# A change to a kernel

A Trainium2 kernel in Tile for eight cores. Each change is traced through the code before it is run; then its result is given, and at the end why.

## The inputs

From the reference program:

~~~python
D_MODEL = 1024
BATCH = 1
SEQ = 2048
DEPTH = 1
NORM_EPS = 1e-6
D_MIX = 2 * D_MODEL
GLA_HEADS = 4
GLA_DK = D_MODEL // (2 * GLA_HEADS)
GLA_DV = D_MODEL // GLA_HEADS
GLA_KEY = GLA_HEADS * GLA_DK
GLA_VAL = GLA_HEADS * GLA_DV
GLA_GATE_RANK = 16
GLA_TAU = 16.0
GLA_CHUNK = 64
SSD_INNER = D_MIX - GLA_VAL
SSD_HEAD_DIM = 64
SSD_HEADS = SSD_INNER // SSD_HEAD_DIM
SSD_GROUPS = 2
SSD_STATE = 128
SSD_CONV = 4
SSD_CHUNK = 128
SSD_CONV_DIM = SSD_INNER + 2 * SSD_GROUPS * SSD_STATE
PROJ_SIZES = (GLA_KEY, GLA_KEY, GLA_VAL, GLA_VAL, GLA_GATE_RANK,
              SSD_INNER, SSD_CONV_DIM, SSD_HEADS)
D_PROJ = sum(PROJ_SIZES)
PROJ_SPLITS = tuple(sum(PROJ_SIZES[:i + 1]) for i in range(len(PROJ_SIZES) - 1))
kernel_name = "hybrid_gla_ssd_parallel_heads"
_drawn_inputs = setup_float32
def setup_float32(seed: int = 0) -> dict:
    key = jax.random.key(0)
    ks = jax.random.split(key, 20)
    f32 = jnp.float32
    nrm = lambda k, shape, s: jax.random.normal(k, shape, f32) * s
    dt0 = jnp.exp(jax.random.uniform(ks[10], (DEPTH, SSD_HEADS), f32,
                                     np.log(1e-3).astype(np.float32), np.log(1e-1).astype(np.float32)))
    return {
        "x": nrm(ks[0], (BATCH, SEQ, D_MODEL), 1.0),
        "c": nrm(ks[1], (BATCH, D_MODEL), 1.0),
        "ada_w": nrm(ks[2], (DEPTH, D_MODEL, 3 * D_MODEL), D_MODEL ** -0.5),
        "ada_b": nrm(ks[3], (DEPTH, 3 * D_MODEL), 0.01),
        "pre_norm_w": 1.0 + nrm(ks[4], (DEPTH, D_MODEL), 0.1),
        "w_in": nrm(ks[5], (DEPTH, D_MODEL, D_PROJ), D_MODEL ** -0.5),
        "gla_gate_w2": nrm(ks[6], (DEPTH, GLA_GATE_RANK, GLA_KEY), GLA_GATE_RANK ** -0.5),
        "gla_gate_b": nrm(ks[7], (DEPTH, GLA_KEY), 0.1),
        "gla_norm_w": 1.0 + nrm(ks[8], (DEPTH, GLA_DV), 0.1),
        "conv_w": nrm(ks[9], (DEPTH, SSD_CONV, SSD_CONV_DIM), SSD_CONV ** -0.5),
        "conv_b": nrm(ks[11], (DEPTH, SSD_CONV_DIM), 0.01),
        "dt_bias": dt0 + jnp.log(-jnp.expm1(-dt0)),
        "a_log": jnp.log(jax.random.uniform(ks[12], (DEPTH, SSD_HEADS), f32, 1.0, 16.0)),
        "d_skip": 1.0 + nrm(ks[13], (DEPTH, SSD_HEADS), 0.1),
        "ssd_norm_w": 1.0 + nrm(ks[14], (DEPTH, SSD_INNER), 0.1),
        "w_out": nrm(ks[15], (DEPTH, D_MIX, D_MODEL), D_MIX ** -0.5),
        "post_norm_w": 1.0 + nrm(ks[16], (DEPTH, D_MODEL), 0.1),
    }
def setup_float32(seed=0):
    import zlib
    import numpy as np
    out = dict(_drawn_inputs(seed))
    spreads = {}
    factors = {'ada_b': 4.112, 'conv_b': 8.0, 'd_skip': 20.717}
    for name, (base, spread) in spreads.items():
        noise = np.random.default_rng([zlib.crc32(name.encode()), seed]).standard_normal(out[name].shape)
        drawn = base * np.exp(spread * noise) if base else spread * noise
        out[name] = __import__('jax').numpy.asarray(drawn.astype(out[name].dtype))
    for name, factor in factors.items():
        out[name] = (out[name] * factor).astype(out[name].dtype)
    return out
def setup_inputs():
    return {k: jnp.asarray(v).astype(jnp.bfloat16) for k, v in setup_float32(0).items()}
~~~

## The kernel

This version passes the check below. Lines that stand in the diff are not repeated here, as marked.

~~~python
# ... lines 1 to 3 stand in the diff
from concourse import mybir
BF = mybir.dt.bfloat16
F32 = mybir.dt.float32
ACT = mybir.ActivationFunctionType
OP = mybir.AluOpType
ALL = [list(range(8))]
R8 = ("core_a", "core_b", "hbm")
EPS = 1e-6
DM = 1024
C_Q, C_K, C_V, C_G, C_GL, C_Z, C_X, C_B, C_C, C_DT = 0, 512, 1024, 2048, 3072, 3088, 4112, 5136, 5392, 5648
def input_shard_spec():
    return {"ada_w": (None, None, R8), "ada_b": (None, R8)}
def kernel(tc, ins, outs):
    nc = tc.nc
    V, S, G, T, SY = nc.vector, nc.scalar, nc.gpsimd, nc.tensor, nc.sync
    out = outs[0][:, :, :]
    ins = {k: v[tuple(slice(None) for _ in v.shape)] for k, v in ins.items()}
    pid = nc.partition_id()
    tri = np.zeros((128, 4, 128), np.float32)
    tri[:, 0] = np.eye(128)
# ... lines 24 to 35 stand in the diff
        W2 = es.enter_context(tc.sbuf_pool(name="work", bufs=4))
        PA = es.enter_context(tc.psum_pool(name="pa", bufs=5))
        PB = es.enter_context(tc.psum_pool(name="pb", bufs=3))
        def sb(shape, dt, name, tag=None):
            return P.tile(shape, dt, name=name, tag=tag or name)
        def pa():
            return PA.tile([128, 512], F32, name="pa", tag="pa")
        def pb(dt=F32):
# ... lines 44 to 132 stand in the diff
        amine = sb([1, 384], F32, "amine")
        V.tensor_tensor(amine[:], pada[0:1, 0:384], adab[:], op=OP.add)
        aall = sb([8, 384], F32, "aall")
        with tc.collective(replica_groups=ALL, shared_outs=[aall[:]], sems=1) as cc:
# ... lines 137 to 176 stand in the diff
        for c in range(2):
            for k in range(8):
                o, i = hT[:, k, 4 + 128 * c:132 + 128 * c], pxt[c][:, 128 * k:128 * k + 128]
                if k % 2:
                    V.tensor_scalar(o, i, sc[:, 0, k:k + 1], sc[:, 1, k:k + 1], op0=OP.mult, op1=OP.add)
                else:
                    S.activation(o, i, ACT.Identity, scale=sc[:, 0, k:k + 1], bias=sc[:, 1, k:k + 1])
        th = sb([128, 8, 4], F32, "th")
        V.tensor_tensor(th[:], pxh[:], sc[:, 2, :].unsqueeze(2).to_broadcast([128, 8, 4]), op=OP.mult)
        V.tensor_tensor(hT[:, :, 0:4], th[:], sc[:, 3, :].unsqueeze(2).to_broadcast([128, 8, 4]), op=OP.add)
        def projT(o, w, j, m=128, lo=4):
            for k in range(8):
                T.matmul(o, w[:, k, j:j + m], hT[:, k, lo:260], start=(k == 0), stop=(k == 7))
        pg = pb()
        projT(pg[0:16, 0:256], w_gl, 0, 16)
        glT = sb([16, 256], BF, "glT")
        V.tensor_copy(glT[:], pg[0:16, 0:256])
        pd = pb()
        for c in range(2):
            for k in range(8):
                T.matmul(pd[:, 16 * c:16 * c + 16], hT[:, k, 4 + 128 * c:132 + 128 * c], w_dt[:, k, :], start=(k == 0), stop=(k == 7))
        zb = sb([128, 4, 256], F32, "zb", "ta")
        for hp in range(2):
            p = pa()
            for h2 in range(2):
                h = 2 * hp + h2
                T.matmul(p[:, 256 * h2:256 * h2 + 256], w2[:, 128 * h:128 * h + 128], glT[:], start=True, stop=True)
            for h2 in range(2):
                h = 2 * hp + h2
                V.tensor_scalar_add(zb[:, h, :], p[:, 256 * h2:256 * h2 + 256], pcol("gla_gate_b", h))
        zb2 = zb[:].rearrange("p h t -> p (h t)")
        az = sb([128, 1024], F32, "az", "tb")
        V.scalar_tensor_tensor(az[:], zb2, -1.0, zb2, op0=OP.mult, op1=OP.min)
        S.activation(az[:], az[:], ACT.Exp)
        S.activation(az[:], az[:], ACT.Ln, bias=1.0)
        V.scalar_tensor_tensor(az[:], zb2, 0.0, az[:], op0=OP.min, op1=OP.subtract)
        bc = sb([128, 8, 128], F32, "bc", "tc")
        V.tensor_tensor_scan(bc[:].rearrange("p a b -> p (a b)"), msk[:].rearrange("p a b -> p (a b)"), az[:], 0.0, op0=OP.mult, op1=OP.add)
        bm = sb([128, 8], F32, "bm")
        V.tensor_copy(bm[:], bc[:, :, 63])
        V.tensor_tensor(bc[:], bc[:], bm[:].unsqueeze(2).to_broadcast([128, 8, 128]), op=OP.subtract)
        eq = sb([128, 4, 256], F32, "eq")
        ek = sb([128, 4, 256], F32, "ek", "te")
        bc2 = bc[:].rearrange("p (h c) t -> p h (c t)", h=4)
        S.activation(eq[:], bc2, ACT.Exp, scale=1.0 / 16)
        S.activation(ek[:], bc2, ACT.Exp, scale=-1.0 / 16)
        fde = sb([128, 3, 8], F32, "fde")
        S.activation(fde[:, 0, :], bm[:], ACT.Exp, scale=1.0 / 16)
        S.activation(fde[:, 1, :], bc[:, :, 127], ACT.Exp, scale=1.0 / 16)
        V.tensor_tensor(fde[:, 2, :], fde[:, 0, :], fde[:, 1, :], op=OP.mult)
        fv = fde[:].rearrange("p x (h c) -> p x h c", c=2)
        mf = sb([128, 4, 4], F32, "mf")
        V.tensor_tensor(mf[:, 0, :], fv[:, 1, :, 0], fv[:, 0, :, 1], op=OP.mult)
        V.tensor_tensor(mf[:, 1, :], fv[:, 1, :, 0], fv[:, 2, :, 1], op=OP.mult)
        V.tensor_tensor(mf[:, 2, :], fv[:, 2, :, 0], fv[:, 0, :, 1], op=OP.mult)
        V.tensor_tensor(mf[:, 3, :], fv[:, 2, :, 0], fv[:, 2, :, 1], op=OP.mult)
        send = sb([128, 8, 264], BF, "send")
        V.memset(send[:], 0.0)
        dx = sb([128, 2, 16], F32, "dx")
        V.tensor_tensor(dx[:], pd[:, 0:32].rearrange("p (c h) -> p c h", c=2), dtb[:].unsqueeze(1).to_broadcast([128, 2, 16]), op=OP.add)
        da = sb([128, 2, 16], F32, "da")
        V.scalar_tensor_tensor(da[:], dx[:], -1.0, dx[:], op0=OP.mult, op1=OP.min)
        S.activation(da[:], da[:], ACT.Exp)
        S.activation(da[:], da[:], ACT.Ln, bias=1.0)
        dt = sb([128, 2, 16], F32, "dt")
        V.scalar_tensor_tensor(dt[:], dx[:], 0.0, da[:], op0=OP.max, op1=OP.add)
        A = sb([128, 16], F32, "A")
        S.activation(A[:], alog[:], ACT.Exp)
        af = sb([128, 2, 16], F32, "af")
        V.scalar_tensor_tensor(af[:], dt[:], -1.0, A[:].unsqueeze(1).to_broadcast([128, 2, 16]), op0=OP.mult, op1=OP.mult)
        ab = sb([128, 2, 16], BF, "ab")
        V.tensor_copy(ab[:], af[:])
        pe = pb()
        ab2 = ab[:].rearrange("p c h -> p (c h)")
        T.matmul(pe[:, 0:32], trils, ab2, start=True, stop=True)
        T.matmul(pe[:, 32:64], ones, ab2, start=True, stop=True)
        dec = sb([128, 2, 2, 16], F32, "dec")
        S.activation(dec[:].rearrange("p a c h -> p (a c h)"), pe[:, 0:64], ACT.Exp)
        wx = sb([128, 3, 16], F32, "wx")
        V.tensor_tensor(wx[:, 0:2, :], dt[:], dec[:, 0], op=OP.mult)
        V.tensor_tensor(wx[:, 2, :], wx[:, 0, :], dec[:, 1, 1], op=OP.mult)
        sd = sb([128, 8, 3], F32, "sd")
        V.tensor_copy(sd[:, :, 0:1].rearrange("p (h v) o -> p h (v o)", v=2), mf[:, 3, :].unsqueeze(2).to_broadcast([128, 4, 2]))
# ... lines 260 to 291 stand in the diff
            for c in range(2):
# ... lines 293 to 299 stand in the diff
                for h2 in range(2):
                    h = 2 * hp + h2
                    T.matmul(p[:, 256 * h2:256 * h2 + 256], kr[:, h, c, :], vr[:, c, 256 * h:256 * h + 256], start=True, stop=True)
                for h2 in range(2):
                    h = 2 * hp + h2
                    pp = p[:, 256 * h2:256 * h2 + 256]
                    if c == 0:
                        V.tensor_scalar_mul(kvf[:, h, :], pp, mf[:, 0, h:h + 1])
# ... lines 308 to 326 stand in the diff
            for g in range(2):
                T.transpose(p[:, (2 * c + g) * 128:(2 * c + g) * 128 + 128], xc[:, 8 + g, 128 * c:128 * c + 128], ident)
        S.copy(br[:].rearrange("p c g n -> p (c g n)"), p[:, 0:512])
        xrow = sb([128, 2, 1024], BF, "xrow")
        for c in range(2):
            p = pb(BF)
            for b in range(8):
                T.transpose(p[:, 128 * b:128 * b + 128], xc[:, b, 128 * c:128 * c + 128], ident)
            S.copy(xrow[:, c, :], p[:])
        xv = xrow[:].rearrange("p c (h d) -> p c h d", d=64)
        xe = sb([128, 3, 16, 64], BF, "xe", "tg")
        xd = sb([128, 2, 16, 64], BF, "xd")
        def bc64(a):
            return a.unsqueeze(2).to_broadcast([128, 16, 64])
# ... lines 341 to 347 stand in the diff
            T.matmul(p[:], br[:, 0, g, :], xe[:, 0, 8 * g:8 * g + 8, :].rearrange("p h d -> p (h d)"), start=True, stop=True)
            S.copy(st0[:, 8 * g:8 * g + 8, :].rearrange("p h d -> p (h d)"), p[:])
            p = pb()
# ... lines 351 to 357 stand in the diff
            cc.wait_inc(rs, inc, acquire=[recv[:]])
        rd = sb([128, 8, 3], F32, "rd")
# ... lines 360 to 376 stand in the diff
            cc.wait_inc(rs, inc, acquire=[sin[:]])
        qd = sb([128, 4, 256], BF, "qd")
        for hp in range(2):
            p = pa()
            for h2 in range(2):
                projT(p[:, 256 * h2:256 * h2 + 256], w_q, 128 * (2 * hp + h2))
            V.scalar_tensor_tensor(qd[:, 2 * hp:2 * hp + 2, :], p[:].rearrange("p (h t) -> p h t", h=2), 128.0 ** -0.5, eq[:, 2 * hp:2 * hp + 2, :], op0=OP.mult, op1=OP.mult)
        at = sb([128, 2, 4, 128], BF, "at")
        for c in range(2):
            p = pb()
# ... lines 387 to 394 stand in the diff
            for g in range(2):
                T.matmul(p[:, (2 * c + g) * 128:(2 * c + g) * 128 + 128], xc[:, 8 + g, 128 * c:128 * c + 128], xc[:, 10 + g, 128 * c:128 * c + 128], start=True, stop=True)
        V.tensor_tensor(cbm[:].rearrange("p c g t -> p (c g) t"), p[:].rearrange("p (x t) -> p x t", x=4), triu.unsqueeze(1).to_broadcast([128, 4, 128]), op=OP.mult)
        for c in range(2):
            for g in range(2):
                V.tensor_tensor(dm[:, c, 8 * g:8 * g + 8, :], dm[:, c, 8 * g:8 * g + 8, :], cbm[:, c, g, :].unsqueeze(1).to_broadcast([128, 8, 128]), op=OP.mult)
                V.tensor_tensor(eb[:, c, 8 * g:8 * g + 8, :], eb[:, c, 8 * g:8 * g + 8, :], xc[:, 10 + g, 128 * c:128 * c + 128].unsqueeze(1).to_broadcast([128, 8, 128]), op=OP.mult)
        gs = sb([128, 8, 256], BF, "gs", "ta")
        zs = sb([128, 8, 256], BF, "zs", "tb")
        for w, d in ((w_g, gs), (w_z, zs)):
            for b in range(4):
# ... lines 406 to 436 stand in the diff
                    h = 2 * hp + h2
                    sx = (s0, s1)[c]
                    for vb in range(2):
                        o = p[:, (2 * h2 + vb) * 128:(2 * h2 + vb) * 128 + 128]
                        T.matmul(o, vr[:, c, 256 * h + 128 * vb:256 * h + 128 * vb + 128], at[:, c, h, :], start=True, stop=False)
                        T.matmul(o, sx[:, h, vb, :], qd[:, h, cs], start=False, stop=True)
                sq = W2.tile([128, 512], BF, name="sq", tag="w1")
                S.activation(sq[:], p[:], ACT.Square)
                for h2 in range(2):
                    h = 2 * hp + h2
                    for vb in range(2):
                        T.matmul(ss_[:, 128 * h:128 * h + 128], ones, sq[:, (2 * h2 + vb) * 128:(2 * h2 + vb) * 128 + 128], start=(vb == 0), stop=(vb == 1))
                pv = p[:].rearrange("p (h v t) -> p h v t", h=2, v=2)
                gv = gs[:].rearrange("p (h v) t -> p h v t", v=2)
                for vb in range(2):
                    V.scalar_tensor_tensor(to[:, 2 * hp:2 * hp + 2, vb, :], pv[:, :, vb, :], pcol("gla_norm_w", vb), gv[:, 2 * hp:2 * hp + 2, vb, cs], op0=OP.mult, op1=OP.mult)
            rg = W2.tile([128, 4, 128], F32, name="rg", tag="rg", bufs=2)
            rsqrt(rg[:].rearrange("p h t -> p (h t)"), ss_[:], 1.0 / 256)
# ... lines 455 to 461 stand in the diff
                    for t2 in range(2):
                        h = 8 * g + 2 * b + t2
                        o = p[64 * t2:64 * t2 + 64, 128 * b:128 * b + 128]
                        sl = (sin[:, h // 2, 128 + 64 * t2:192 + 64 * t2], ssd1[:, h // 2, 64 * t2:64 * t2 + 64])[c]
                        T.matmul(o, xd[:, c, h, :], dm[:, c, h, :], start=True, stop=False)
                        T.matmul(o, sl, eb[:, c, h, :], start=False, stop=True)
                yt = W2.tile([128, 4, 128], BF, name="yt", tag="w1")
                for b in range(4):
                    V.scalar_tensor_tensor(yt[:, b, :], xc[:, 4 * g + b, cs], dcol[:, 4 * g + b:4 * g + b + 1], p[:, 128 * b:128 * b + 128], op0=OP.mult, op1=OP.add)
                V.tensor_tensor(y2[:, 4 * g:4 * g + 4, :], yt[:], zs[:, 4 * g:4 * g + 4, cs], op=OP.mult)
                sq = W2.tile([128, 512], BF, name="sq", tag="w1")
                S.activation(sq[:], y2[:, 4 * g:4 * g + 4, :].rearrange("p a t -> p (a t)"), ACT.Square)
                for b in range(4):
                    T.matmul(ss_[:, 128 * g:128 * g + 128], ones, sq[:, 128 * b:128 * b + 128], start=(b == 0), stop=(b == 3))
            rg = W2.tile([128, 2, 128], F32, name="rgs", tag="w1")
# ... lines 477 to 501 stand in the diff
                cc.wait_inc(rs, inc, acquire=[hd])
            ov = out[0].rearrange("(r c p) d -> c p r d", c=2, p=128)
            SY.dma_start(out=ov[c], in_=hd)
~~~

## The check

Each version is built for the chip and then run in the instruction-level simulator with its race detector on. The run must end, and the outputs must be finite and agree with the reference within bounds. A version can fail by a data race, a semaphore race, a deadlock, NaN or inf, wrong values, a read of memory that it has not written, or a refusal by the build. The simulator fills memory that was never written with NaN and refuses most reads of bytes that still belong to an earlier tile. Tile gives a tile its slot at its first write; tiles of one tag take their slots in the order in which the code first writes them, while other ready work may be reordered; a deadlock over slots is found when the kernel is built.

## Change 1, to the kernel above

~~~diff
--- before.py
+++ after.py
@@ -1,3 +1,4 @@
+import ml_dtypes
 import numpy as np
 import concourse.bass as bass
 import concourse.tile as tile
@@ -24,12 +25,15 @@
     tri[:, 1] = np.triu(np.ones((128, 128)))
     tri[:, 2] = np.tril(np.ones((128, 128)), -1)
     tri[:, 3] = 1.0
-    c_tri = nc.inline_tensor(tri.reshape(128, 512), name="c_tri")
+    c_tri = nc.inline_tensor(tri.reshape(128, 512).astype(ml_dtypes.bfloat16), name="c_tri")
+    sel = np.zeros((8, 4, 128), np.float32)
+    sel[:, 3, 0:8] = np.eye(8)
+    for i in range(3):
+        sel[5 + i, i, :] = 1.0
+    c_sel = nc.inline_tensor(sel.reshape(8, 512), name="c_sel")
     flg = np.ones((8, 128), np.float32)
     flg[0] = 0.0
     c_flag = nc.inline_tensor(flg, name="c_flag")
-    smask = np.ones((1024,), np.float32)
-    smask[::128] = 0.0
     from contextlib import ExitStack
     with ExitStack() as es:
         P = es.enter_context(tc.sbuf_pool(name="main", bufs=1))
@@ -44,89 +48,79 @@
             return PB.tile([128, 512 if dt == F32 else 1024], dt, name="pb", tag="pb")
         def dma(o, i):
             return SY.dma_start(out=o, in_=i)
-        prow = sb([96, 128], BF, "prow")
+        crow = sb([8, 128], BF, "crow")
+        dma(crow[:], ins["c"][0].rearrange("(b p) -> b p", p=128))
+        adaw = sb([128, 8, 384], BF, "adaw", "tg")
+        dma(adaw[:], ins["ada_w"][0].rearrange("(k p) n -> p k n", p=128))
+        cb = sb([128, 4, 128], BF, "cb")
+        S.dma_start(out=cb[:], in_=c_tri[:, :].rearrange("p (a b) -> p a b", a=4))
+        xr = sb([128, 2, DM], BF, "xr")
+        xh = W2.tile([4, DM], BF, name="xh", tag="w2", bufs=3)
+        S.dma_start(out=xr[:], in_=ins["x"][0, bass.ds(pid * 256, 256), :].rearrange("(c p) d -> p c d", p=128))
+        S.dma_start(out=xh[:], in_=ins["x"][0, bass.ds((pid * 256 + 2044) % 2048, 4), :])
+        adab = sb([1, 384], BF, "adab")
+        dma(adab[:], ins["ada_b"])
+        sels = sb([8, 4, 128], F32, "sels")
+        S.dma_start(out=sels[:], in_=c_sel[:, :].rearrange("p (a b) -> p a b", a=4))
+        flag = sb([128, 1], F32, "flag")
+        S.dma_start(out=flag[:], in_=c_flag[bass.ds(pid, 1), :].rearrange("a p -> p a"))
+        prow = sb([88, 128], BF, "prow")
         r = 0
         offs = {}
-        for nm, n in (("c", 8), ("pre_norm_w", 8), ("gla_gate_b", 4), ("gla_norm_w", 2), ("conv_w", 48), ("conv_b", 12), ("ssd_norm_w", 8)):
+        for nm, n in (("pre_norm_w", 8), ("conv_w", 48), ("conv_b", 12), ("gla_gate_b", 4), ("gla_norm_w", 2), ("ssd_norm_w", 8)):
             src = ins[nm][0]
             if nm == "conv_w":
                 src = src.rearrange("a (b p) -> (a b) p", p=128)
             else:
                 src = src.rearrange("(b p) -> b p", p=128)
-            SY.dma_start(out=prow[r:r + n, :], in_=src)
+            G.dma_start(out=prow[r:r + n, :], in_=src)
             offs[nm] = r
             r += n
         NR = r
-        adaw = sb([128, 8, 384], BF, "adaw", "tg")
-        dma(adaw[:], ins["ada_w"][0].rearrange("(k p) n -> p k n", p=128))
-        adab = sb([1, 384], BF, "adab")
-        dma(adab[:], ins["ada_b"])
-        xr = sb([128, 2, DM], BF, "xr")
-        xh = W2.tile([4, DM], BF, name="xh", tag="w2")
-        SY.dma_start(out=xr[:], in_=ins["x"][0, bass.ds(pid * 256, 256), :].rearrange("(c p) d -> p c d", p=128))
-        SY.dma_start(out=xh[:], in_=ins["x"][0, bass.ds((pid * 256 + 2044) % 2048, 4), :])
-        cons = W2.tile([128, 4, 128], F32, name="cons", tag="w2")
-        S.dma_start(out=cons[:], in_=c_tri[:, :].rearrange("p (a b) -> p a b", a=4))
-        flag = sb([128, 1], F32, "flag")
-        S.dma_start(out=flag[:], in_=c_flag[bass.ds(pid, 1), :].rearrange("a p -> p a"))
+        w2 = sb([16, 512], BF, "w2")
+        dma(w2[:], ins["gla_gate_w2"][0])
         dtb = sb([128, 16], BF, "dtb")
-        S.dma_start(out=dtb[:], in_=ins["dt_bias"].to_broadcast([128, 16]))
+        dma(dtb[:], ins["dt_bias"].to_broadcast([128, 16]))
         alog = sb([128, 16], BF, "alog")
-        S.dma_start(out=alog[:], in_=ins["a_log"].to_broadcast([128, 16]))
-        pnw = sb([128, DM], BF, "pnw")
-        S.dma_start(out=pnw[:], in_=ins["post_norm_w"].to_broadcast([128, DM]))
-        dcol = sb([128, 8], BF, "dcol")
-        dsk = ins["d_skip"].rearrange("a (b t) -> t (a b)", t=2)
-        for t2 in range(2):
-            S.dma_start(out=dcol[64 * t2:64 * t2 + 64, :], in_=dsk[t2:t2 + 1, :].to_broadcast([64, 8]))
-        w2 = sb([16, 512], BF, "w2")
-        S.dma_start(out=w2[:], in_=ins["gla_gate_w2"][0])
+        dma(alog[:], ins["a_log"].to_broadcast([128, 16]))
         win = ins["w_in"][0].rearrange("(k p) n -> p k n", p=128)
-        def wload(c0, n, name, tag=None):
-            t = sb([128, 8, n], BF, name, tag)
-            dma(t[:], win[:, :, c0:c0 + n])
-            return t
-        w_gl = wload(C_GL, 16, "w_gl")
-        w_dt = wload(C_DT, 16, "w_dt")
-        w_k = wload(C_K, 512, "w_k")
-        w_v = [wload(C_V + 512 * i, 512, f"w_v{i}") for i in range(2)]
-        w_b = wload(C_B, 256, "w_b")
-        w_x = [wload(C_X + 512 * i, 512, f"w_x{i}") for i in range(2)]
-        w_q = wload(C_Q, 512, "w_q")
-        w_c = wload(C_C, 256, "w_c")
-        w_g = [wload(C_G + 512 * i, 512, f"w_g{i}") for i in range(2)]
-        w_z = [wload(C_Z + 512 * i, 512, f"w_z{i}", ("w_k", "w_v0")[i]) for i in range(2)]
-        w_o = []
-        for i in range(4):
-            t = sb([128, 4, DM], BF, f"w_o{i}", ("w_v1", "w_x0", "w_x1", "w_q")[i])
-            dma(t[:], ins["w_out"][0].rearrange("(k p) n -> p k n", p=128)[:, 4 * i:4 * i + 4, :])
-            w_o.append(t)
-        cb = sb([128, 4, 128], BF, "cb")
-        V.tensor_copy(cb[:], cons[:])
-        id8 = sb([8, 8], F32, "id8")
-        V.tensor_copy(id8[:], cons[0:8, 0, 0:8])
+        wout = ins["w_out"][0].rearrange("(k p) n -> p k n", p=128)
+        def wload(t, c0, n, o=0):
+            dma(t[:, :, o:o + n], win[:, :, c0:c0 + n])
+        w_gl = sb([128, 8, 16], BF, "w_gl")
+        w_dt = sb([128, 8, 16], BF, "w_dt")
+        w_v = sb([128, 8, 1024], BF, "w_v")
+        w_x = sb([128, 8, 1024], BF, "w_x")
+        w_b = sb([128, 8, 256], BF, "w_b")
+        w_c = sb([128, 8, 256], BF, "w_c")
+        w_k = sb([128, 8, 512], BF, "w_k")
+        w_q = sb([128, 8, 512], BF, "w_q")
+        w_g = sb([128, 8, 1024], BF, "w_g")
+        wload(w_gl, C_GL, 16)
+        wload(w_dt, C_DT, 16)
+        wload(w_v, C_V, 512)
+        wload(w_b, C_B, 256)
         ident, triu, trils, ones = (cb[:, i, :] for i in range(4))
+        id8 = sels[:, 3, 0:8]
         epsd = sb([128, 1], F32, "epsd")
         V.memset(epsd[:], EPS)
-        msk = W2.tile([128, 8, 128], BF, name="msk", tag="w2")
+        msk = W2.tile([128, 8, 128], BF, name="msk", tag="w2", bufs=3)
         V.memset(msk[:], 1.0)
         V.memset(msk[:, :, 0:1], 0.0)
         S.preload_act_table_set("natural_log_exp_and_others")
         def rsqrt(o, i, scale):
             S.activation(o, i, ACT.Ln, bias=epsd[0:i.shape[0], :], scale=scale)
             S.activation(o, o, ACT.Exp, scale=-0.5)
-        pt = pb(BF)
-        T.transpose(pt[:, 0:NR], prow[0:NR, :], ident[0:NR, 0:NR])
-        par = sb([128, NR], F32, "par")
-        V.tensor_copy(par[:], pt[:, 0:NR])
-        def pcol(nm, i):
-            return par[:, offs[nm] + i:offs[nm] + i + 1]
+        pc = pb(BF)
+        T.transpose(pc[:, 0:8], crow[:], ident[0:8, 0:8])
+        ccol = sb([128, 8], F32, "ccol")
+        V.tensor_copy(ccol[:], pc[:, 0:8])
         ce = sb([128, 8], F32, "ce")
-        S.activation(ce[:], par[:, 0:8], ACT.Exp, scale=-1.0)
+        S.activation(ce[:], ccol[:], ACT.Exp, scale=-1.0)
         V.tensor_scalar_add(ce[:], ce[:], 1.0)
         V.reciprocal(ce[:], ce[:])
         cact = sb([128, 8], BF, "cact")
-        V.tensor_tensor(cact[:], ce[:], par[:, 0:8], op=OP.mult)
+        V.tensor_tensor(cact[:], ce[:], ccol[:], op=OP.mult)
         pada = pb()
         for k in range(8):
             T.matmul(pada[0:1, 0:384], cact[:, k:k + 1], adaw[:, k, :], start=(k == 0), stop=(k == 7))
@@ -137,40 +131,75 @@
             (rs,) = cc.sems
             inc = cc.remote_dma_broadcast_einops(aall[:], amine[:], remote_sem=rs, repeat="R p f -> S (R p) f")
             cc.wait_inc(rs, inc, acquire=[aall[:]])
-        agd = nc.dram_tensor("agd", [8, 384], F32)
-        S.dma_start(out=agd[:, :], in_=aall[:])
+        V.tensor_copy(w_v[0:1, 0, 512:513], aall[0:1, 0:1])
+        wload(w_v, C_V + 512, 512, 512)
+        wload(w_x, C_X, 512)
+        wload(w_x, C_X + 512, 512, 512)
+        wload(w_k, C_K, 512)
+        wload(w_q, C_Q, 512)
+        wload(w_c, C_C, 256)
+        wload(w_g, C_G, 512)
+        wload(w_g, C_G + 512, 512, 512)
+        dcol = sb([128, 8], BF, "dcol")
+        dsk = ins["d_skip"].rearrange("a (b t) -> t (a b)", t=2)
+        for t2 in range(2):
+            dma(dcol[64 * t2:64 * t2 + 64, :], dsk[t2:t2 + 1, :].to_broadcast([64, 8]))
+        pnw = sb([128, DM], BF, "pnw")
+        dma(pnw[:], ins["post_norm_w"].to_broadcast([128, DM]))
+        w_z = sb([128, 8, 1024], BF, "w_z", "w_v")
+        wload(w_z, C_Z, 512)
+        wload(w_z, C_Z + 512, 512, 512)
+        w_o = []
+        for i, (tag, n) in enumerate((("w_x", 8), ("w_k", 4), ("w_q", 4))):
+            t = sb([128, n, DM], BF, f"w_o{i}", tag)
+            for j in range(0, n, 4):
+                b = len(w_o)
+                dma(t[:, j:j + 4, :], wout[:, b:b + 4, :])
+                w_o += [(t, j + q) for q in range(4)]
+        def wo(b):
+            t, j = w_o[b]
+            return t[:, j, :]
         ss = sb([128, 3], F32, "ss")
         V.memset(ss[:], 1.0)
-        junk = W2.tile([128, DM], BF, name="junk", tag="w2")
-        for c in range(2):
-            junk = W2.tile([128, DM], BF, name="junk", tag="w2")
+        junk = W2.tile([128, DM], BF, name="junk", tag="w2", bufs=3)
+        for c in range(2):
+            junk = W2.tile([128, DM], BF, name="junk", tag="w2", bufs=3)
             S.activation(junk[:], xr[:, c, :], ACT.Square, accum_out=ss[:, c:c + 1])
-        junk = W2.tile([128, DM], BF, name="junk", tag="w2")
+        junk = W2.tile([128, DM], BF, name="junk", tag="w2", bufs=3)
         S.activation(junk[0:4, :], xh[:], ACT.Square, accum_out=ss[0:4, 2:3])
         rst = sb([128, 3], F32, "rst")
         rsqrt(rst[:], ss[:], 1.0 / DM)
         xn = sb([128, 2, DM], BF, "xn", "td")
-        xhn = W2.tile([4, DM], BF, name="xhn", tag="w2")
+        xhn = W2.tile([4, DM], BF, name="xhn", tag="w2", bufs=3)
         for c in range(2):
             V.tensor_scalar_mul(xn[:, c, :], xr[:, c, :], rst[:, c:c + 1])
         V.tensor_scalar_mul(xhn[:], xh[:], rst[0:4, 2:3])
         pxt = []
         for c in range(2):
-            p = pa().bitcast(BF) if False else PA.tile([128, 1024], BF, name="pa", tag="pa")
+            p = PA.tile([128, 1024], BF, name="pa", tag="pa")
             for k in range(8):
                 T.transpose(p[:, 128 * k:128 * k + 128], xn[:, c, 128 * k:128 * k + 128], ident)
             pxt.append(p)
         pxh = PA.tile([128, 8, 4], BF, name="pa", tag="pa")
         for k in range(8):
             T.transpose(pxh[:, k, :], xhn[:, 128 * k:128 * k + 128], ident[0:4, 0:4])
+        pt = pb(BF)
+        T.transpose(pt[:, 0:NR], prow[0:NR, :], ident[0:NR, 0:NR])
+        par = sb([128, NR], F32, "par")
+        V.tensor_copy(par[:], pt[:, 0:NR])
+        def pcol(nm, i):
+            return par[:, offs[nm] + i:offs[nm] + i + 1]
+        diag = sb([128, 48, 128], BF, "diag", "th")
+        for i in range(48):
+            V.tensor_scalar_mul(diag[:, i, :], ident, pcol("conv_w", i))
         pst = pb()
         for j in range(3):
-            T.transpose(pst[:, 8 * j:8 * j + 8], aall[:, 128 * j:128 * j + 128], id8[:])
+            T.transpose(pst[:, 8 * j:8 * j + 8], aall[:, 128 * j:128 * j + 128], id8)
         sc = sb([128, 4, 8], F32, "sc")
         ad = sb([128, 8, 3], F32, "ad")
         V.tensor_copy(ad[:].rearrange("p r j -> p j r"), pst[:, 0:24].rearrange("p (j r) -> p j r", j=3))
         adv = ad[:].rearrange("p r j -> p (r j)")
-        V.scalar_tensor_tensor(sc[:, 0, :], adv[:, 8:16], 1.0, par[:, 8:16], op0=OP.add, op1=OP.mult)
+        V.scalar_tensor_tensor(sc[:, 0, :], adv[:, 8:16], 1.0, par[:, 0:8], op0=OP.add, op1=OP.mult)
         V.tensor_copy(sc[:, 1, :], adv[:, 0:8])
         V.tensor_scalar_mul(sc[:, 2:4, :], sc[:, 0:2, :], flag[:])
         hT = sb([128, 8, 260], BF, "hT")
@@ -260,32 +289,51 @@
         V.tensor_tensor(sd[:, :, 1:3], dec[:, 1, 0].rearrange("p (s t) -> p s t", t=2), dec[:, 1, 1].rearrange("p (s t) -> p s t", t=2), op=OP.mult)
         V.tensor_copy(send[:, :, 256:259], sd[:])
         V.tensor_tensor(send[:, :, 259:262], sd[:], send[:, :, 256:259], op=OP.subtract)
-        ua = sb([128, 2, 16, 128], BF, "ua", "th")
-        for c in range(2):
-            for h in range(16):
-                G.tensor_scalar_mul(ua[:, c, h, :], triu, af[:, c, h:h + 1])
+        vr = sb([128, 2, 1024], BF, "vr")
+        for c in range(2):
+            for i in range(2):
+                p = pa()
+                for k in range(8):
+                    T.matmul(p[:], hT[:, k, 4 + 128 * c:132 + 128 * c], w_v[:, k, 512 * i:512 * i + 512], start=(k == 0), stop=(k == 7))
+                S.copy(vr[:, c, 512 * i:512 * i + 512], p[:])
         dm = sb([128, 2, 16, 128], BF, "dm")
         eb = sb([128, 2, 16, 128], BF, "eb")
         for c in range(2):
             for h4 in range(4):
-                u = ua[:, c, 4 * h4:4 * h4 + 4, :].rearrange("p h t -> p (h t)")
+                ua = W2.tile([128, 4, 128], BF, name="ua", tag="ua", bufs=2)
+                for h in range(4):
+                    V.tensor_scalar_mul(ua[:, h, :], triu, af[:, c, 4 * h4 + h:4 * h4 + h + 1])
+                u = ua[:].rearrange("p h t -> p (h t)")
                 for lhs, dst in ((trils, dm), (ones, eb)):
-                    p = pa()
+                    p = pb()
                     T.matmul(p[:], lhs, u, start=True, stop=True)
                     S.activation(dst[:, c, 4 * h4:4 * h4 + 4, :].rearrange("p h t -> p (h t)"), p[:], ACT.Exp)
+        xc = sb([128, 12, 256], BF, "xc")
+        def conv(w, j0, blk0, n):
+            for b2 in range(0, n, 2):
+                po = pb()
+                for i2 in range(2):
+                    b = b2 + i2
+                    blk = blk0 + b
+                    p = pa()
+                    projT(p[:, 0:260], w, j0 + 128 * b, lo=0)
+                    pr = W2.tile([128, 260], BF, name="pr", tag="pr")
+                    if i2:
+                        V.tensor_copy(pr[:], p[:, 0:260])
+                    else:
+                        S.copy(pr[:], p[:, 0:260])
+                    o = po[:, 256 * i2:256 * i2 + 256]
+                    for i in range(4):
+                        T.matmul(o, diag[:, 12 * i + blk, :], pr[:, 1 + i:257 + i], start=(i == 0), stop=(i == 3))
+                    S.activation(xc[:, blk, :], o, ACT.Silu, bias=pcol("conv_b", blk))
+        conv(w_b, 0, 8, 2)
+        conv(w_x, 0, 0, 8)
         kd = sb([128, 4, 256], BF, "kd")
         for hp in range(2):
             p = pa()
             for h2 in range(2):
                 projT(p[:, 256 * h2:256 * h2 + 256], w_k, 128 * (2 * hp + h2))
             V.tensor_tensor(kd[:, 2 * hp:2 * hp + 2, :], p[:].rearrange("p (h t) -> p h t", h=2), ek[:, 2 * hp:2 * hp + 2, :], op=OP.mult)
-        vr = sb([128, 2, 1024], BF, "vr")
-        for c in range(2):
-            for i in range(2):
-                p = pa()
-                for k in range(8):
-                    T.matmul(p[:], hT[:, k, 4 + 128 * c:132 + 128 * c], w_v[i][:, k, :], start=(k == 0), stop=(k == 7))
-                S.copy(vr[:, c, 512 * i:512 * i + 512], p[:])
         kr = sb([128, 4, 2, 128], BF, "kr")
         p = pb(BF)
         for h in range(4):
@@ -293,7 +341,7 @@
                 T.transpose(p[:, (2 * h + c) * 128:(2 * h + c) * 128 + 128], kd[:, h, 128 * c:128 * c + 128], ident)
         V.tensor_copy(kr[:].rearrange("p h c k -> p (h c k)"), p[:])
         kvf = sb([128, 4, 256], F32, "kvf", "td")
-        tmp = sb([128, 4, 256], F32, "tmp", "tf")
+        tmp = sb([128, 4, 256], F32, "tmp", "ta")
         for c in range(2):
             for hp in range(2):
                 p = pb()
@@ -308,19 +356,6 @@
                         V.tensor_scalar_mul(tmp[:, h, :], pp, mf[:, 1, h:h + 1])
                     else:
                         V.scalar_tensor_tensor(send[:, 2 * h:2 * h + 2, 0:128], pp.rearrange("p (v x) -> p v x", v=2), fv[:, 1, h, 1:2], tmp[:, h, :].rearrange("p (v x) -> p v x", v=2), op0=OP.mult, op1=OP.add)
-        xc = sb([128, 12, 256], BF, "xc")
-        def conv(w, j, blk):
-            p = pa()
-            projT(p[:, 0:260], w, j, lo=0)
-            acc = W2.tile([128, 256], F32, name="acc", tag="w1")
-            V.tensor_scalar(acc[:], p[:, 1:257], pcol("conv_w", blk), pcol("conv_b", blk), op0=OP.mult, op1=OP.add)
-            for i in range(1, 4):
-                V.scalar_tensor_tensor(acc[:], p[:, 1 + i:257 + i], pcol("conv_w", 12 * i + blk), acc[:], op0=OP.mult, op1=OP.add)
-            S.activation(xc[:, blk, :], acc[:], ACT.Silu)
-        for g in range(2):
-            conv(w_b, 128 * g, 8 + g)
-        for b in range(8):
-            conv(w_x[b // 4], 128 * (b % 4), b)
         br = sb([128, 2, 2, 128], BF, "br")
         p = pb(BF)
         for c in range(2):
@@ -341,7 +376,7 @@
         for i, c in ((0, 0), (2, 0), (1, 1)):
             V.tensor_tensor(xe[:, i], xv[:, c], bc64(wx[:, i, :]), op=OP.mult)
         for c in range(2):
-            G.tensor_tensor(xd[:, c], xv[:, c], bc64(dt[:, c, :]), op=OP.mult)
+            V.tensor_tensor(xd[:, c], xv[:, c], bc64(dt[:, c, :]), op=OP.mult)
         st0 = sb([128, 16, 64], F32, "st0")
         for g in range(2):
             p = pb()
@@ -351,7 +386,7 @@
             T.matmul(p[:], br[:, 0, g, :], xe[:, 2, 8 * g:8 * g + 8, :].rearrange("p h d -> p (h d)"), start=True, stop=False)
             T.matmul(p[:], br[:, 1, g, :], xe[:, 1, 8 * g:8 * g + 8, :].rearrange("p h d -> p (h d)"), start=False, stop=True)
             S.copy(send[:, 4 * g:4 * g + 4, 128:256], p[:].rearrange("p (s x) -> p s x", s=4))
-        recv = sb([128, 8, 264], BF, "recv")
+        recv = sb([128, 8, 264], BF, "recv", "tc")
         with tc.collective(replica_groups=ALL, shared_outs=[recv[:]], sems=1) as cc:
             (rs,) = cc.sems
             inc = cc.remote_dma_broadcast_einops(recv[:], send[:], remote_sem=rs, rearrange="R p S f -> S p R f")
@@ -360,17 +395,15 @@
         V.tensor_tensor(rd[:], recv[:, :, 256:259], recv[:, :, 259:262], op=OP.add)
         back = sb([128, 8, 256], BF, "back", "te")
         V.memset(back[:, 0, :], 0.0)
-        prev = W2.tile([128, 256], F32, name="sp", tag="w1")
-        V.memset(prev[:], 0.0)
-        for i in range(7):
+        V.tensor_copy(back[:, 1, :], recv[:, 0, 0:256])
+        prev = recv[:, 0, 0:256]
+        for i in range(1, 7):
             cur = W2.tile([128, 256], F32, name="sp", tag="w1")
-            V.scalar_tensor_tensor(cur[:, 0:128], prev[:, 0:128], rd[:, i, 0:1], recv[:, i, 0:128], op0=OP.mult, op1=OP.add)
-            for t2 in range(2):
-                lo = 128 + 64 * t2
-                V.scalar_tensor_tensor(cur[:, lo:lo + 64], prev[:, lo:lo + 64], rd[:, i, 1 + t2:2 + t2], recv[:, i, lo:lo + 64], op0=OP.mult, op1=OP.add)
+            for j, lo, hi in ((0, 0, 128), (1, 128, 192), (2, 192, 256)):
+                V.scalar_tensor_tensor(cur[:, lo:hi], prev[:, lo:hi], rd[:, i, j:j + 1], recv[:, i, lo:hi], op0=OP.mult, op1=OP.add)
             S.copy(back[:, i + 1, :], cur[:])
             prev = cur
-        sin = sb([128, 8, 256], BF, "sin", "tc")
+        sin = sb([128, 8, 256], BF, "sin", "send")
         with tc.collective(replica_groups=ALL, shared_outs=[sin[:]], sems=1) as cc:
             (rs,) = cc.sems
             inc = cc.remote_dma_broadcast_einops(sin[:], back[:], remote_sem=rs, rearrange="R p S f -> S p R f")
@@ -387,8 +420,7 @@
             for h in range(4):
                 T.matmul(p[:, 128 * h:128 * h + 128], kd[:, h, 128 * c:128 * c + 128], qd[:, h, 128 * c:128 * c + 128], start=True, stop=True)
             V.tensor_tensor(at[:, c], p[:].rearrange("p (h t) -> p h t", h=4), triu.unsqueeze(1).to_broadcast([128, 4, 128]), op=OP.mult)
-        for g in range(2):
-            conv(w_c, 128 * g, 10 + g)
+        conv(w_c, 0, 10, 2)
         cbm = sb([128, 2, 2, 128], BF, "cbm")
         p = pb()
         for c in range(2):
@@ -406,31 +438,36 @@
                 p = pa()
                 for b2 in range(2):
                     j = 2 * b + b2
-                    projT(p[:, 256 * b2:256 * b2 + 256], w[j // 4], 128 * (j % 4))
+                    projT(p[:, 256 * b2:256 * b2 + 256], w, 128 * j)
                 S.activation(d[:, 2 * b:2 * b + 2, :].rearrange("p a t -> p (a t)"), p[:], ACT.Silu)
         for i in range(8):
-            V.tensor_scalar_mul(w_o[2 + i // 4][:, i % 4, :], w_o[2 + i // 4][:, i % 4, :], pcol("ssd_norm_w", i))
+            V.tensor_scalar_mul(wo(8 + i), wo(8 + i), pcol("ssd_norm_w", i))
         gbc = sb([128, DM], F32, "gbc", "tg")
-        SY.dma_start(out=gbc[:], in_=agd[:, :].rearrange("(o r) f -> o (r f)", o=1)[:, 2048:3072].to_broadcast([128, DM]))
-        G.tensor_tensor(gbc[:], gbc[:], pnw[:], op=OP.mult)
+        for c0, pieces in ((0, ((0, 128, 384), (1, 0, 256))), (512, ((1, 256, 384), (2, 0, 384)))):
+            p = pb()
+            o = 0
+            for i, lo, hi in pieces:
+                T.matmul(p[:, o:o + hi - lo], sels[:, i, :], aall[:, lo:hi], start=True, stop=True)
+                o += hi - lo
+            V.tensor_tensor(gbc[:, c0:c0 + 512], p[:], pnw[:, c0:c0 + 512], op=OP.mult)
         s0 = sb([128, 4, 2, 128], BF, "s0", "kr")
         s1 = sb([128, 4, 2, 128], BF, "s1", "eq")
         for h in range(4):
             si = sin[:, 2 * h:2 * h + 2, 0:128]
             V.tensor_scalar_mul(s0[:, h], si, fv[:, 0, h, 0:1])
             V.scalar_tensor_tensor(s1[:, h], si, mf[:, 2, h:h + 1], kvf[:, h, :].rearrange("p (v x) -> p v x", v=2), op0=OP.mult, op1=OP.add)
-        t1 = sb([128, 16, 64], F32, "t1", "tf")
+        t1 = sb([128, 16, 64], F32, "t1", "te")
         sv = sin[:, :, 128:256].rearrange("p s (t d) -> p s t d", d=64)
         for t2 in range(2):
             V.tensor_tensor(t1[:].rearrange("p (s t) d -> p s t d", t=2)[:, :, t2, :], sv[:, :, t2, :], dec[:, 1, 0].rearrange("p (s t) -> p s t", t=2)[:, :, t2].unsqueeze(2).to_broadcast([128, 8, 64]), op=OP.mult)
         ssd1 = sb([128, 8, 128], BF, "ssd1", "xrow")
         V.tensor_tensor(ssd1[:].rearrange("p s x -> p (s x)"), t1[:].rearrange("p h d -> p (h d)"), st0[:].rearrange("p h d -> p (h d)"), op=OP.add)
         mixT = sb([128, 16, 256], BF, "mixT", "th")
-        hout = nc.dram_tensor("hout", [2, 128, 8, DM], BF)
+        og = [sb([128, 8, DM], BF, f"og{i}", ("w_g", "w_v")[i]) for i in range(2)]
         for c in range(2):
             cs = slice(128 * c, 128 * c + 128)
             ss_ = pb()
-            to = W2.tile([128, 4, 2, 128], BF, name="to", tag="w2")
+            to = W2.tile([128, 4, 2, 128], BF, name="to", tag="w2", bufs=3)
             for hp in range(2):
                 p = pa()
                 for h2 in range(2):
@@ -455,7 +492,7 @@
             for h in range(4):
                 V.tensor_tensor(mixT[:, 2 * h:2 * h + 2, cs], to[:, h], rg[:, h, :].unsqueeze(1).to_broadcast([128, 2, 128]), op=OP.mult)
             ss_ = pb()
-            y2 = W2.tile([128, 8, 128], BF, name="y2", tag="w2")
+            y2 = W2.tile([128, 8, 128], BF, name="y2", tag="w2", bufs=3)
             for g in range(2):
                 p = pa()
                 for b in range(4):
@@ -477,25 +514,27 @@
             rsqrt(rg[:].rearrange("p h t -> p (h t)"), ss_[:, 0:256], 1.0 / 512)
             for g in range(2):
                 V.tensor_tensor(mixT[:, 8 + 4 * g:12 + 4 * g, cs], y2[:, 4 * g:4 * g + 4, :], rg[:, g, :].unsqueeze(1).to_broadcast([128, 4, 128]), op=OP.mult)
+        for c in range(2):
+            cs = slice(128 * c, 128 * c + 128)
             fs = W2.tile([128, 2], F32, name="fs", tag="fs")
             pos = []
             for i in range(2):
                 p = pa()
                 for b in range(16):
-                    T.matmul(p[:], mixT[:, b, cs], w_o[b // 4][:, b % 4, 512 * i:512 * i + 512], start=(b == 0), stop=(b == 15))
+                    T.matmul(p[:], mixT[:, b, cs], wo(b)[:, 512 * i:512 * i + 512], start=(b == 0), stop=(b == 15))
                 sq = W2.tile([128, 512], BF, name="sq", tag="w1")
                 S.activation(sq[:], p[:], ACT.Square, accum_out=fs[:, i:i + 1])
                 pos.append(p)
             fr = W2.tile([128, 1], F32, name="fr", tag="fr")
             V.tensor_tensor(fr[:], fs[:, 0:1], fs[:, 1:2], op=OP.add)
             rsqrt(fr[:], fr[:], 1.0 / DM)
-            ob = W2.tile([128, DM], BF, name="ob", tag="w2")
+            ob = W2.tile([128, DM], BF, name="ob", tag="w2", bufs=3)
             for i in range(2):
                 sl = slice(512 * i, 512 * i + 512)
                 res = W2.tile([128, 512], F32, name="res", tag="rg", bufs=2)
                 V.scalar_tensor_tensor(res[:], pos[i][:], fr[:], gbc[:, sl], op0=OP.mult, op1=OP.mult)
                 V.tensor_tensor(ob[:, sl], res[:], xr[:, c, sl], op=OP.add)
-            hd = hout[c]
+            hd = og[c][:]
             with tc.collective(replica_groups=ALL, shared_outs=[hd], sems=1) as cc:
                 (rs,) = cc.sems
                 inc = cc.remote_dma_broadcast_einops(hd, ob[:], remote_sem=rs, repeat="R p f -> S p R f")
~~~

### Trace

1. Hunks in order.
 - Constants: `c_tri` is stored as bf16; new `c_sel` [8,512] F32; `smask` dropped.
 - Loads: `crow`, `cb`, `sels`, `prow` [88,128] on the gpsimd queue; weights become whole tiles `w_v`, `w_x`, `w_g`; tag `w2` gets `bufs=3`.
 - After the first collective: a one-element copy into `w_v`, later loads, `w_z` on tag `w_v`, `w_o*` on tags `w_x`, `w_k`, `w_q`; `agd` goes.
 - Norm part: `pt` and `par` move down; new `diag` [128,48,128] BF on tag `th`; `id8` is a slice of `sels`.
 - Middle: `vr` moves up; `ua` becomes a work tile; `conv` runs on the tensor engine; `tmp` on `ta`; `xd` moves to vector.
 - Exchange: `recv` on `tc`, `sin` on `send`; the recurrence starts at `recv[:, 0]`.
 - Tail: `gbc` by matmul, `t1` on `te`, `og` on `w_g`/`w_v`, output loop split from the mix loop.

2. Parameter offsets. The new order gives pre_norm_w 0, conv_w 8, conv_b 56, gla_gate_b 68, gla_norm_w 72, ssd_norm_w 74, and `NR` = 82, within 88 rows. `par[:, 0:8]` in the `sc` line is pre_norm_w, and `ccol` replaces the old `par[:, 0:8]`. `dma(crow[:], ...)` writes those eight rows before the transpose. Indices agree.

3. Does `bufs=3` on `w2` starve? The first writes are `xh`, `msk`, junk c=0, junk c=1, the last junk, `xhn`; the `junk` made before the loop is never written. `xh` and `msk` hold two slots for a while. The junks have no later reader, so they pass through the third in turn, and `xhn` follows them. `xh` ends at the write of `xhn`. No cycle, given a free-slot pool as in the old four-slot order, which also had `xh` live past junk c=1.

4. The added `V.tensor_copy(w_v[0:1, 0, 512:513], aall[0:1, 0:1])` is overwritten by `wload(w_v, C_V + 512, 512, 512)`, which waits on it. It is a delay only; the data under the `vr` matmuls is complete.

5. Weight tags. `w_z` waits for the `w_v` readers, which are the `vr` matmuls; these need `hT` and `w_v` only. `w_o0` waits for `conv(w_x...)`, `w_o1` for `kd`, `w_o2` for `qd`. Sizes match: 8·1024·2 = 16384 bytes, 4·1024·2 = 8192 bytes. None of these readers needs `w_z` or `w_o`, so these tags alone form no loop.

6. Tag `th` carries `diag`. Which other tiles share it, and in what order are they first written? `mixT` names it outright. The helper is `return P.tile(shape, dt, name=name, tag=tag or name)`, so a tile without a tag takes its name as its tag. The unchanged line `th = sb([128, 8, 4], F32, "th")` therefore also belongs to tag `th`. The pool is `tc.sbuf_pool(name="main", bufs=1)`: one slot.
 First writes in code order are now:
 - `V.tensor_scalar_mul(diag[:, i, :], ident, pcol("conv_w", i))`, i = 0..47, placed before `pst`;
 - `V.tensor_tensor(th[:], pxh[:], ...)`, after the `hT` activations;
 - `mixT`.
 Before the change the order was `th`, `ua`, `mixT`, where `th` was finished after one use.

7. Can `diag` give up the slot before `th` needs it? Its readers are `T.matmul(o, diag[:, 12 * i + blk, :], pr[:, 1 + i:257 + i], ...)` in `conv`. The first trip is `conv(w_b, 0, 8, 2)` with b = 0, blk = 8, i = 0, which reads `pr[:, 1:257]`. A middle trip is `conv(w_x, 0, 0, 8)`, and the last is `conv(w_c, 0, 10, 2)`, b = 1, blk = 11, i = 3. `pr` is copied from `p[:, 0:260]`, filled by `projT(p[:, 0:260], w, j0 + 128 * b, lo=0)`, whose moving operand is `hT[:, k, 0:260]`. That takes in columns 0 to 3. Their writer is `V.tensor_tensor(hT[:, :, 0:4], th[:], ...)`, which reads `th`.
 So `th` needs the slot of `diag`; `diag` is released after the conv matmuls; those need `pr`, then `hT[:, :, 0:4]`, then `th`. The loop is closed, with no second slot. Could `th` go first through reordering? Tiles of one tag are first written in code order, and `diag` stands first. The cycle cannot be broken on any schedule.

8. Remaining places. `gbc`: 2048 = 5·384 + 128, so row 5 gives 128:384, row 6 all, row 7 all. The pieces are 256 + 256 and 128 + 384, and `sel[5 + i, i, :]` picks the rows. Each half is one 512-column bank, and all operands are F32. Values agree.

9. `conv` arithmetic: taps `pr[:, 1 + i:257 + i]` end at column 260, the same shifts as the old vector code, and `diag` is symmetric, so the transposed stationary operand does no harm. The two halves of `po` share a bank, but group 0 ends and is read by the `Silu` activation before group 1's first matmul. The Trainium skill's PSUM page says `first_mm` clears written-bits, not data; group 0 is complete by then, so its values are intact.

10. Recurrence: with zero start, state 0 equals `recv[:, 0]`; `range(1, 7)` fills `back` slots 2 to 7, and slots 0 and 1 are set apart. `tmp` follows `zb` on `ta`, and `t1` follows `back` on `te`. `sin` over `send` and `t1` over `back` rest on the source side of the broadcasts being tracked. The printed lines do not show that, and it lies after the cycle anyway.

11. Weighing. The cycle over the single `th` slot is certain and is met while the kernel is built, before any data moves. The reuse of broadcast sources is only possible and comes later. The forecast is a deadlock over slots: `th` waits for `diag`, and `diag` waits on matmuls that need `th`.

Verdict before the run: it deadlocks (chance of passing: 3 in 100).

### Result

The version deadlocked.

~~~text
concourse.bass_interp.DeadlockException: Deadlock detected!
Tile th_336 (needed by I-337, InstTensorTensor from kernel.py::214) is waiting for a slot of tag 'th' (without tag= or offset=, a tile's tag is its name) of pool 'main' (bufs=1); all of that tag's slots are held by diag_260.
Tile back_858 (needed by I-859, InstMemset from kernel.py::397) is waiting for a slot of tag 'te' of pool 'main' (bufs=1); all of that tag's slots are held by ek_389.
Tile w_o0_205 (needed by I-206, InstDMACopy from kernel.py::50) is waiting for a slot of tag 'w_x' of pool 'main' (bufs=1); all of that tag's slots are held by w_x_145.
Tile w_o1_208 (needed by I-209, InstDMACopy from kernel.py::50) is waiting for a slot of tag 'w_k' of pool 'main' (bufs=1); all of that tag's slots are held by w_k_148.
Tile w_o2_210 (needed by I-211, InstDMACopy from kernel.py::50) is waiting for a slot of tag 'w_q' of pool 'main' (bufs=1); all of that tag's slots are held by w_q_149.
If the tiles on a line above must be live at the same time, raise bufs= for their tag or give some of them another tag.
Core 0, ins I-338, InstTensorTensor from kernel.py::215 deadlocked waiting for instruction I-337, InstTensorTensor from kernel.py::214 to complete in instruction I-338
Core 0, ins I-564, InstMatmult from kernel.py::218 deadlocked waiting for instruction I-338, InstTensorTensor from kernel.py::215 to complete in instruction I-564
Core 0, ins I-565, InstMatmult from kernel.py::218 deadlocked waiting for instruction I-338, InstTensorTensor from kernel.py::215 to complete in instruction I-565
Core 0, ins I-565, InstMatmult from kernel.py::218 deadlocked waiting for instruction I-564, InstMatmult from kernel.py::218 to start in instruction I-565
Core 0, ins I-566, InstMatmult from kernel.py::218 deadlocked waiting for instruction I-565, InstMatmult from kernel.py::218 to start in instruction I-566
Core 0, ins I-568, InstMatmult from kernel.py::218 deadlocked waiting for instruction I-567, InstMatmu
~~~

## Trying a fix

Steps 6 and 7 found it: `th_336` (I-337, line 214) waits for the one slot of tag 'th', held by `diag_260`; I-338 and the matmuls from I-564 follow. `th` needs a slot outside that tag; tag `da` has one of equal size, used only later.

~~~diff
--- before.py
+++ after.py
@@ -211,5 +211,5 @@
                 else:
                     S.activation(o, i, ACT.Identity, scale=sc[:, 0, k:k + 1], bias=sc[:, 1, k:k + 1])
-        th = sb([128, 8, 4], F32, "th")
+        th = sb([128, 8, 4], F32, "th", "da")
         V.tensor_tensor(th[:], pxh[:], sc[:, 2, :].unsqueeze(2).to_broadcast([128, 8, 4]), op=OP.mult)
         V.tensor_tensor(hT[:, :, 0:4], th[:], sc[:, 3, :].unsqueeze(2).to_broadcast([128, 8, 4]), op=OP.add)
~~~

`th` no longer waits for `diag`; `da` waits only for the add into `hT[:, :, 0:4]`, which does not need `da`. Both tiles take 128 bytes per partition, so the space total stays. The waits on `te`, `w_x`, `w_k` and `w_q` end once the convolutions and projections run. What the deadlock hid is still untested: `sin` over `send`, SBUF receivers `og`, and bf16 rounding in `pr`. A pass is likely. Chance of passing: 80 in 100.

The patched version passed the check.

The pass confirms that moving `th` to tag `da` ends the deadlock and that nothing it hid fails the check: `sin` over `send`, SBUF receivers `og` and bf16 `pr` all stay in place; the patched version was not run on a chip. The patch cures the fault and keeps the whole change. It gives up only the freedom to write `da` before the add that reads `th`.

## Why change 1 failed

The deciding rule is that a tile without `tag=` or `offset=` takes its name as its tag, and that a pool with `bufs=1` gives each tag one slot where, as in `sb`, the tile passes no `bufs=` of its own. It stands in the helper `sb` and in the message. Before the change the same sharing did no harm: `th` was first written ahead of `ua` and `mixT`, and its one reader, the add into `hT[:, :, 0:4]`, needed neither of them.

On a chip. The build stops while the instructions are being ordered, so no program exists and nothing reaches a chip.

The trace in hindsight. Steps 6 and 7 decided it, and both hold. Step 5's "None of these readers needs `w_z` or `w_o`" holds too: the waits of `w_o0`, `w_o1` and `w_o2` in the message do not close the loop.

Step 10 left open whether the sources of the broadcasts are tracked when `sin` takes the slot of `send` and `t1` that of `back`. The patched version keeps both lines and passes, which closes the doubt for the simulator only. Step 3 assumed a free-slot pool; the message lists no `w2` wait, and the patched version passes with `bufs=3`.

To carry over. When a change gives a tile an explicit tag in a pool with `bufs=1`, search for every other tile on that tag, an untagged tile whose name equals it included, and check whether any use of an earlier holder depends on a later one.
